# A change to a kernel

A Trainium2 kernel in Tile. Each change is traced through the code before it is run; then its result is given, and at the end why.

## The inputs

From the reference program:

~~~python
D_MODEL = 1024
BATCH = 1
SEQ = 2048
DEPTH = 1
MIX_WIDTH = D_MODEL
FOURIER_WIDTH = MIX_WIDTH // 2
FOURIER_GROUPS = 8
FOURIER_GROUP_DIM = FOURIER_WIDTH // FOURIER_GROUPS
HYENA_WIDTH = MIX_WIDTH - FOURIER_WIDTH
HYENA_ORDER = 2
SHORT_CONV = 3
POS_BANDS = 16
POS_EMB_DIM = 1 + 2 * POS_BANDS
FILTER_HIDDEN = 64
FILTER_INNER_LAYERS = 2
N_DIRECTIONS = 2
IN_WIDTH = FOURIER_WIDTH + (HYENA_ORDER + 1) * HYENA_WIDTH
D_FF = 4 * D_MODEL
DECAY_TARGET = 1e-2
FAST_DECAY_PCT = 0.3
SLOW_DECAY_PCT = 1.5
MAX_DECAY = math.log(DECAY_TARGET) / FAST_DECAY_PCT
MIN_DECAY = math.log(DECAY_TARGET) / SLOW_DECAY_PCT
EPS = 1e-5
kernel_name = 'hybrid_fnet_hyena_parallel_block'
_drawn_inputs = setup_inputs
def setup_inputs(seed: int = 0) -> dict:
    key = jax.random.key(seed)
    ks = jax.random.split(key, 20)
    f32 = jnp.float32
    def nrm(k, shape, scale):
        return jax.random.normal(k, shape, f32) * scale
    def gain(k, shape):
        return 1.0 + 0.02 * jax.random.normal(k, shape, f32)
    return {
        'x': jax.random.normal(ks[0], (BATCH, SEQ, D_MODEL), f32),
        'g_mix': gain(ks[1], (DEPTH, D_MODEL)),
        'w_in': nrm(ks[2], (DEPTH, D_MODEL, IN_WIDTH), D_MODEL ** -0.5),
        'conv_w': nrm(ks[3], (DEPTH, SHORT_CONV, (HYENA_ORDER + 1) * HYENA_WIDTH), SHORT_CONV ** -0.5),
        'conv_b': nrm(ks[4], (DEPTH, (HYENA_ORDER + 1) * HYENA_WIDTH), 0.01),
        'filt_w0': nrm(ks[5], (DEPTH, POS_EMB_DIM, FILTER_HIDDEN), POS_EMB_DIM ** -0.5),
        'filt_b0': nrm(ks[6], (DEPTH, FILTER_HIDDEN), 0.1),
        'filt_w_inner': nrm(ks[7], (DEPTH, FILTER_INNER_LAYERS, FILTER_HIDDEN, FILTER_HIDDEN), FILTER_HIDDEN ** -0.5),
        'filt_b_inner': nrm(ks[8], (DEPTH, FILTER_INNER_LAYERS, FILTER_HIDDEN), 0.1),
        'filt_freq': gain(ks[9], (DEPTH, FILTER_HIDDEN)),
        'filt_w_out': nrm(ks[10], (DEPTH, FILTER_HIDDEN, HYENA_ORDER * N_DIRECTIONS * HYENA_WIDTH), FILTER_HIDDEN ** -0.5),
        'long_d': nrm(ks[11], (DEPTH, HYENA_ORDER, HYENA_WIDTH), 0.1),
        'g_fourier': gain(ks[12], (DEPTH, FOURIER_WIDTH)),
        'g_hyena': gain(ks[13], (DEPTH, HYENA_WIDTH)),
        'w_out': nrm(ks[14], (DEPTH, MIX_WIDTH, D_MODEL), MIX_WIDTH ** -0.5),
        'g_mlp': gain(ks[15], (DEPTH, D_MODEL)),
        'w_fc1': nrm(ks[16], (DEPTH, D_MODEL, D_FF), D_MODEL ** -0.5),
        'w_fc2': nrm(ks[17], (DEPTH, D_FF, D_MODEL), D_FF ** -0.5),
        'g_final': gain(ks[18], (D_MODEL,)),
    }
def setup_inputs(seed=0):
    import zlib
    import numpy as np
    out = dict(_drawn_inputs(seed))
    spreads = {}
    factors = {'g_fourier': 5.386, 'g_hyena': 5.459, 'g_mlp': 3.789, 'g_final': 2.909}
    for name, (base, spread) in spreads.items():
        noise = np.random.default_rng([zlib.crc32(name.encode()), seed]).standard_normal(out[name].shape)
        drawn = base * np.exp(spread * noise) if base else spread * noise
        out[name] = __import__('jax').numpy.asarray(drawn.astype(out[name].dtype))
    for name, factor in factors.items():
        out[name] = (out[name] * factor).astype(out[name].dtype)
    return out
~~~

## The kernel

This version passes the check below. Parts that the changes do not touch are left out, as marked.

~~~python
import math
from contextlib import ExitStack
import numpy as np
import concourse.bass as bass
import concourse.tile as tile
from concourse import mybir
from concourse._compat import with_exitstack
F32 = mybir.dt.float32
FR = mybir.dt.float32r
BF16 = mybir.dt.bfloat16
AF = mybir.ActivationFunctionType
ALU = mybir.AluOpType
EPS = 1e-5
MAX_DECAY = math.log(1e-2) / 0.3
MIN_DECAY = math.log(1e-2) / 1.5
TAU = 2.0 * math.pi
MAGIC = 1.5 * 2.0**23
TAU_PARTS = (6.28125, 0.0019350051879882812, 3.019916e-07)
PI_IN = 3.1415925
def _tables():
    f32, f64 = np.float32, np.float64
    tau = 2.0 * np.pi
    T = {}
# ... lines 24 to 50 left out
    for sp in range(2):
# ... lines 52 to 85 left out
    FF = np.zeros((64, 2, 17, 2, 2, 64), f64)
# ... lines 87 to 91 left out
    R = np.zeros((2, 64, 128), f64)
# ... lines 93 to 102 left out
def _fourier_order():
    order = []
    for b in range(2):
        gs = range(4 * b, 4 * b + 4)
        order += [64 * g + k for g in gs for k in range(1, 32)]
        order += [64 * g + k for c in (gs[:2], gs[2:]) for k in (0, 32) for g in c]
        order += [64 * g + 64 - k for g in gs for k in range(1, 32)]
    return order
P = 128
NT = 16
ORDER = ("m1", "m2", "m6", "m5", "m7", "m3", "m4")
@with_exitstack
def hybrid_block(ctx: ExitStack, tc: tile.TileContext, A, out):
    nc = tc.nc
    DRAM, PSUM = bass.MemoryType.DRAM, bass.MemoryType.PSUM
    dram = ctx.enter_context(tc.tile_pool(name="dram", bufs=1, space=DRAM))
    def scratch(name, shape):
        return dram.tile(shape, F32, tag=name, name=name)
# ... lines 121 to 131 left out
    cpool = ctx.enter_context(tc.tile_pool(name="cpool", bufs=1))
    ps = ctx.enter_context(tc.tile_pool(name="ps", bufs=2, space=PSUM))
    small = ctx.enter_context(tc.tile_pool(name="small", bufs=8))
    def pool(name, side="left"):
        return tc.tile_pool(name=name, bufs=1, side=side, reuse_waits="tile")
    def pa(nm):
        return ps.tile([P, 512], F32, tag="a", name=nm, bufs=8)
    def load(pl, tag, shape, src, bufs=1):
        t = pl.tile(shape, F32, tag=tag, name=tag, bufs=bufs)
        nc.sync.dma_start(t, src)
        return t
    ident = load(cpool, "ident", [P, P], A["ident"])
    gmix = load(cpool, "gmix", [P, 8], A["g_mix"])
    ones = cpool.tile([P, P], F32, tag="ones", name="ones")
    nc.vector.memset(ones, 1.0)
    def split(hi, lo, src, scale=None, eng=None):
        if scale is None:
            nc.scalar.copy(hi, src)
            (eng or nc.vector).tensor_sub(lo, src, hi)
        else:
            nc.scalar.mul(hi, src, scale)
            nc.vector.scalar_tensor_tensor(out=lo, in0=src, scalar=scale, in1=hi, op0=ALU.mult, op1=ALU.subtract)
    def mm3(o, lh, ll, rh, rl, start, stop, more=False):
        nc.tensor.matmul(o, lhsT=lh, rhs=rh, start=start, stop=False, skip_group_check=more)
        nc.tensor.matmul(o, lhsT=lh, rhs=rl, start=False, stop=False, skip_group_check=more)
        nc.tensor.matmul(o, lhsT=ll, rhs=rh, start=False, stop=stop, skip_group_check=more)
    def rsqrt(v, pl, nm, keep=None):
        s, r = (pl.tile(list(v.shape), F32, tag=f"{a}_{nm}", name=f"{a}_{nm}") for a in ("sq", "rc"))
        q = pl.tile(list(v.shape), F32, tag=f"nw_{nm}{keep or ''}", name=f"nw_{nm}", bufs=keep)
# ... lines 161 to 172 left out
    def rms(src, width, junk, nm, keep=None):
        ssq = small.tile([P, 1], F32, tag="ssq", name=f"ssq_{nm}")
        nc.scalar.activation(junk, src, AF.Square, accum_out=ssq)
        v = small.tile([P, 1], F32, tag="var", name=f"v_{nm}")
        nc.vector.tensor_scalar(out=v, in0=ssq, scalar1=1.0 / width, scalar2=EPS, op0=ALU.mult, op1=ALU.add)
        return rsqrt(v, small, "s", keep)
    def transposed(src, nm):
        for b in (0, 4):
            pt = pa(f"pt_{nm}")
            for k in range(4):
                nc.tensor.transpose(pt[:, 128 * k : 128 * k + 128], src[:, 128 * (b + k) : 128 * (b + k) + 128], ident)
            yield b, pt.rearrange("p (k t) -> p k t", k=4)
    x_t = A["x"].rearrange("(p t) d -> p t d", t=NT)
    def fourier_weights(wp):
# ... lines 187 to 189 left out
        for k in range(9):
            if k < 8:
# ... lines 192 to 195 left out
                wt[k] = wp.tile([P, 4, 128], F32, tag="wt", name="wt", bufs=2)
                nc.scalar.copy(wt[k], p.rearrange("p (c d) -> p c d", c=4))
            if k:
# ... lines 199 to 201 left out
                wr = wp.tile([P, 512], F32, tag="wr", name="wr", bufs=2)
# ... lines 203 to 205 left out
    def filter_hidden(fh):
# ... lines 207 to 210 left out
        for half in range(2):
            cur = {}
            for layer in range(3):
                for q in (2 * half, 2 * half + 1):
# ... lines 215 to 218 left out
                    a = fh.tile([P, 512], F32, tag="arg", name="arg", bufs=2)
                    nc.vector.tensor_scalar(out=a, in0=p, scalar1=fb[:, layer : layer + 1], scalar2=fb[:, 3:4], op0=ALU.add, op1=ALU.mult)
                    n = fh.tile([P, 512], F32, tag="turn", name="turn")
# ... lines 222 to 226 left out
                    if layer < 2:
                        cur[q] = fh.tile([P, 512], F32, tag="hid", name="hid", bufs=2)
# ... lines 229 to 231 left out
                    emb = fh.tile([P, 8, P], F32, tag="emb", name="emb", bufs=2)
# ... lines 233 to 239 left out
    def weights_in(wp, sets, stage):
        w = {}
        for h, s in enumerate(sets):
            src = wfd if s < 0 else A["w_in"][:, (1536, 512, 1024)[s] : (1536, 512, 1024)[s] + 512]
            for k in range(8):
                hi, lo = (wp.tile([P, 512], FR, tag=f"{n}{h}{k}", name=f"{n}{h}{k}") for n in ("wh", "wl"))
                pl, tag, bufs = stage[(8 * h + k) % len(stage)]
                if tag != "xt":
                    t = pl.tile([P, 512], F32, tag=tag, name="st", bufs=bufs)
                    nc.sync.dma_start(t, src[128 * k : 128 * k + 128, :])
                elif k % 2 == 0:
                    two = pl.tile([P, 2, 512], F32, tag=tag, name="st2", bufs=bufs)
# ... lines 252 to 261 left out
    def project(ip, fx, cps, sets, uf):
# ... lines 263 to 265 left out
        def fetch(i):
            if uf is None and i < NT:
                t = order[i]
                xts[t] = fx.tile([P, 1024], F32, tag="xt", name="xt", bufs=2)
                for c in (slice(0, 512), slice(512, 1024)) if i == 0 else (slice(0, 1024),):
                    nc.sync.dma_start(xts[t][:, c], x_t[:, t, c])
        def norm(t, xt):
            junk = xt if t == 15 else ip.tile([P, 1024], BF16, tag="junk", name="junk")
            rx[t] = rms(xt, 1024, junk, "x", NT)
        def front(t):
            xh = ip.tile([P, 8, P], FR, tag="xh", name="xh", bufs=2)
            xl = ip.tile([P, 8, P], FR, tag="xl", name="xl", bufs=2)
            xc = ip.tile([P, 8, P], F32, tag="xc", name="xc", bufs=2)
# ... lines 279 to 290 left out
        def convolve(t, h, s, p, r):
            cp, cw = cps[h], cws[s]
            def term(j, tag, bufs):
                m = cp.tile([P, 512], F32, tag=f"{tag}_{h}", name=tag, bufs=bufs)
                nc.vector.scalar_tensor_tensor(out=m, in0=p, scalar=r, in1=cw[:, j, :], op0=ALU.mult, op1=ALU.mult)
                return m
            def neighbour(j, d):
                full = cp.tile([P, 512], F32, tag=f"m2_{h}", name="full")
                nc.scalar.mul(full, p, r)
                m = cp.tile([P, 512], F32, tag=f"nb{j}_{h}", name="nb")
# ... lines 301 to 309 left out
            def finish(acc, m, tt):
                nc.vector.tensor_add(acc, acc, m)
                nc.sync.dma_start(gd[s][:, tt, :], acc)
# ... lines 313 to 335 left out
        after = [[i + 1] if h == 0 and i < 15 else [] for i, h in parts]
        if uf is not None:
            after[1:3] = [], [2]
        for at, (i, h) in enumerate(parts):
# ... lines 340 to 366 left out
            if at % 2:
                yield
    def turned(dst, c, src):
        nc.vector.transpose(dst.rearrange("p c f e -> p c e f")[:, 8 * c : 8 * c + 8], src)
    def fourier(fp, uf, e1f, ffs):
        groups = [(0,)] + [(f, f + 1) for f in range(1, 17, 2)]
        G = fp.tile([P, 128, 32, 2], F32, tag="Gf", name="Gf")
# ... lines 374 to 379 left out
        def rows(i):
            n, p = len(groups[i]), pa("pf2")
            neg = fp.tile([P, 2, P], F32, tag="neg", name="neg", bufs=2)[:, 0:n]
# ... lines 383 to 398 left out
            sb = fp.tile([P, 2, 2, 62], F32, tag="sb", name="sb", bufs=2)[:, 0:n]
            nc.scalar.copy(sb, v[:, :, 132:256].rearrange("p s (c j) -> p s c j", c=2))
            row = fp.tile([P, 2, 388], F32, tag="row", name="row", bufs=2)[:, 0:n]
            def part(c, w):
                return row[:, :, c : c + 2 * w].rearrange("p s (c j) -> p s c j", c=2)
# ... lines 404 to 412 left out
    def filters(ctx, tp, fx, fp, gp, zp, zzs, norms, emb, wo, e1k, f2, dk8, tabs):
        e1h, e1l = (fp.tile([P, P], FR, tag=n, name=n) for n in ("e1h", "e1l"))
        split(e1h, e1l, e1k)
        longd = fp.tile([P, 8], F32, tag="longd", name="longd")
# ... lines 417 to 419 left out
        class Unit:
            def __init__(self, ct, n):
                self.ct, self.n = ct, n
            def generate(self, q):
                if q == 0:
                    i = units.index(self)
                    if i in (1, 4):
                        k = zp.tile([P, 2, 8, 32, 16], FR, tag="zz", name="k")
                        self.k = [k[:, j] for j in range(2)]
                    else:
                        self.k = [(sp if i in (2, 5, 7) else fp).tile([P, 8, 32, 16], FR, tag=n, name=n) for n in ("kh", "kl")]
                    self.acc = fp.tile([P, 4, 128], F32, tag="acc", name="acc", bufs=2)
# ... lines 432 to 438 left out
                for i in range(4):
                    nc.tensor.matmul(
                        p[:, 128 * i : 128 * i + 128], lhsT=emb[:, 4 * q + i, :], rhs=wo[:, self.n, 128 * self.ct : 128 * self.ct + 128], start=True, stop=True
                    )
                k4 = fp.tile([P, 4, 128], F32, tag="kt", name="kt", bufs=2)
                nc.vector.tensor_mul(k4, p.rearrange("p (l c) -> p l c", l=4), dec)
                if q == 0:
                    self.k0 = fp.tile([1, 128], F32, tag="k0", name="k0", bufs=2)
                    nc.vector.tensor_copy(self.k0, k4[0:1, 0, :])
                hi, lo = (t.rearrange("p c l j -> p l c j")[:, 4 * q : 4 * q + 4] for t in self.k)
                split(hi, lo, k4.rearrange("p l (c j) -> p l c j", c=8), None, nc.gpsimd if q % 2 and self is not units[7] else nc.vector)
                if q == 0:
                    nc.scalar.square(self.acc, k4)
                else:
                    sq = fp.tile([P, 4, 128], F32, tag="sqr", name="sqr", bufs=2)
# ... lines 454 to 458 left out
            def normalise(self):
                i = units.index(self)
                p = pa("psum_k")
                nc.tensor.matmul(p[:, 0:1], lhsT=self.acc[:, 0, :], rhs=ones[:, 0:1], start=True, stop=True)
                v = fp.tile([P, 1], F32, tag="vk", name="vk", bufs=2)
                nc.vector.tensor_scalar(out=v, in0=p[:, 0:1], scalar1=EPS, scalar2=None, op0=ALU.add)
                self.sc = rsqrt(v, fp, "k", 8)
                self.dk = fp.tile([P, 1], F32, tag="dk", name="dk", bufs=2)
                nc.vector.tensor_scalar(out=self.dk, in0=v, scalar1=self.sc, scalar2=longd[:, i : i + 1], op0=ALU.mult, op1=ALU.mult)
                if self.n:
                    both = fp.tile([P, 1], F32, tag="both", name="both", bufs=2)
                    nc.vector.tensor_scalar(out=both, in0=self.sc, scalar1=units[i - 4].sc, scalar2=None, op0=ALU.mult)
                    self.diag = fp.tile([P, 128], F32, tag="diag", name="diag")
                    nc.scalar.mul(self.diag, ident, both)
            def skip(self):
                p = pa("pdk")[0:1, 0:128]
                nc.tensor.matmul(p, lhsT=self.dk, rhs=ident, start=True, stop=False)
                nc.tensor.matmul(p, lhsT=ones[0:1, 0:1], rhs=self.k0, start=False, stop=True)
                hi, lo = (t[0:1, :, 0, :] for t in self.k)
                k0 = p.rearrange("p (c j) -> p c j", c=8)
                nc.scalar.copy(hi, k0)
                nc.vector.tensor_sub(lo, k0, hi)
                if self.n:
                    p = pa("pdiag")
                    nc.tensor.matmul(p[:, 0:128], lhsT=ones, rhs=self.diag, start=True, stop=True)
                    nc.scalar.copy(norms[:, self.ct], p[:, 0:128])
            def scale(self, q, eng):
                z = zzs[0][:, 4 * q : 4 * q + 4, 128 * self.ct : 128 * self.ct + 128]
                eng.tensor_mul(z, z, norms[:, self.ct : self.ct + 1, :].broadcast_to([P, 4, 128]))
            def stage1(self, c):
                if c == 0 and self is units[7]:
                    self.G = fp.tile([P, 64, 32, 2], F32, tag="kh", name="Gk")
                elif c == 0:
                    self.G = gp.tile([P, 64, 32, 2], F32, tag="Gk", name="Gk")
                p = pa("pk1")
                mm3(p, e1h, e1l, self.k[0][:, c], self.k[1][:, c], True, True)
                turned(self.G, c, p.rearrange("p (l c e) -> p c e l", c=8, e=2))
            def stage2(self, q):
                p = pa("pk2")
                for j in range(4):
                    nc.tensor.matmul(p[:, 128 * j : 128 * j + 128], lhsT=f2[:, 4 * q + j, :], rhs=self.G[:, :, 4 * q + j], start=True, stop=True)
                if q % 2 == 0:
                    self.ks = sp.tile([P, 8, 128], F32, tag="ks", name="ks", bufs=3)
                nc.scalar.copy(self.ks[:, 4 * (q % 2) : 4 * (q % 2) + 4, :], p.rearrange("p (f c) -> p f c", f=4))
                if q % 2:
                    dst = kd[self.ct][self.n].rearrange("h p s x -> (p s) h x")[:, :, 512 * q - 512 : 512 * q + 512]
                    nc.sync.dma_start(dst, self.ks.rearrange("p (h f) c -> p h (f c)", h=1).broadcast_to([P, 2, 1024]))
        units = [Unit(ct, n) for n in range(2) for ct in range(4)]
        decs = {}
        def decay(k):
            if k < 32:
                u, q = units[k // 4], 8 * (k % 4)
                pl, tag = (fx, "xt") if k >= 8 and k % 2 else (fp, "dec")
                decs[k] = pl.tile([P, 8, 128], F32, tag=tag, name="dec", bufs=2)
                nc.sync.dma_start(decs[k], A["decay"][u.ct][:, q : q + 8, :])
        for u in units[:2]:
            for q in range(8):
# ... lines 516 to 520 left out
                yield
        sp = ctx.enter_context(pool("spectra", "right"))
        GENERATE = [(3, 5, 7, 7, 9, 11, 13, 15)] * 5 + [(7, 8, 9, 10, 11, 12, 13, 15)]
        LOAD = {(5, 0): 0, (5, 8): 1, (6, 0): 2, (6, 8): 3}
        SCALE = {(6, 5): 0, (6, 6): 1, (6, 8): 2, (6, 9): 3, (6, 10): 4, (6, 11): 5, (7, 10): 6, (7, 12): 7}
        LAST = ((), (), (), (), (), (0, 1, 2), (3, 4, 5), (6, 7))
        for i, u in enumerate(units):
            new = units[i + 1] if i < 7 else None
            def others(step):
# ... lines 530 to 533 left out
                if (i, step) == (6, 5):
                    tabs.append(tp.tile([P, 32, P], F32, tag="emb", name="f2h"))
                    for f in range(0, 32, 8):
                        nc.sync.dma_start(tabs[0][:, f : f + 8], A["f2"][:, f : f + 8])
                if (i, step) in LOAD:
                    cs = slice(128 * LOAD[i, step], 128 * LOAD[i, step] + 128)
                    if not zzs:
                        zzs.append(zp.tile([P, NT, 512], F32, tag="zz", name="zz"))
# ... lines 542 to 561 left out
    def hyena(hp, wp, rp, zz, e1, b1, f2, a2, work):
        def big(nm):
            return (rp if nm == "W" else wp).tile([P, 64, 32, 2], F32, tag=nm, name=nm, bufs=1 if nm == "W" else 2)
        class Block:
            def __init__(self, n, ct):
                self.n, self.ct = n, ct
                self.cs = slice(128 * ct, 128 * ct + 128)
                self.y, self.ahead = {}, {}
            def load(self):
                self.xg = hp.tile([P, NT, 128], F32, tag="xg", name="xg", bufs=2)
                nc.sync.dma_start(self.xg, gd[1 + self.n][:, :, self.cs])
            def spectrum(self, q):
                if self is blocks[7] and q > 3:
                    if q == 4:
                        self.room = rp.tile([P, 4, 2, 4, 128], F32, tag="W", name="ks4")
                    ks = self.room[:, q - 4]
                else:
                    ks = hp.tile([P, 2, 4, 128], F32, tag="ks", name="ks", bufs=4)
                src = kd[self.ct][self.n].rearrange("h p s x -> (h p) s x")[:, :, 512 * q : 512 * q + 512]
                nc.sync.dma_start(ks.rearrange("p s f c -> p s (f c)"), src)
                if q == 0:
                    nc.scalar.copy(ks[64:65, 0, 0, :], ks[64:65, 1, 0, :])
                    for h in (0, 64):
                        nc.gpsimd.memset(ks[h : h + 1, 1, 0, :], 0.0)
                return ks
            def first(self, c):
                if c == 0:
                    self.G = big("G")
                p = pa("pz1")
                lo = 128 * self.ct + 16 * c
                for sp in range(2):
                    nc.tensor.matmul(p[:, 256 * sp : 256 * sp + 256], lhsT=e1[:, sp, :], rhs=zz[:, :, lo : lo + 16], start=True, stop=True)
                turned(self.G, c, p.rearrange("p (l c e) -> p c e l", c=8, e=2))
            def second(self, q):
                ks = self.ahead.pop(q) if q in self.ahead else self.spectrum(q)
                p = pa("pz2")
                for j in range(4):
                    nc.tensor.matmul(p[:, 128 * j : 128 * j + 128], lhsT=f2[:, 4 * q + j, :], rhs=self.G[:, :, 4 * q + j], start=True, stop=True)
                p3 = p.rearrange("p (f c) -> p f c", f=4)
                zs = hp.tile([P, 4, 128], F32, tag="zs", name="zs", bufs=4)
                nc.scalar.mul(zs[0:64], p3[64:128], -1.0)
                nc.scalar.copy(zs[64:128], p3[0:64])
                y = hp.tile([P, 4, 128], F32, tag="y", name="y", bufs=5)
                nc.vector.tensor_mul(y, p3, ks[:, 0])
                nc.gpsimd.tensor_mul(zs, zs, ks[:, 1])
                (nc.gpsimd if q in ((0, 1) if self is blocks[7] else (0, 1, 2, 3)) else nc.vector).tensor_add(y, y, zs)
                self.y[q] = y
            def inverse(self, q):
                if q == 0:
                    self.V = big("V")
                p = pa("pv")
                for j in range(4):
                    nc.tensor.matmul(p[:, 128 * j : 128 * j + 128], lhsT=a2[:, 4 * q + j, :], rhs=self.y[q][:, j, :], start=True, stop=True)
                nc.scalar.copy(self.V[:, :, 4 * q : 4 * q + 4].rearrange("p c f e -> p f c e"), p.rearrange("p (f c e) -> p f c e", f=4, e=2))
            def turn(self, c):
                if c == 0:
                    self.W = big("G" if self is blocks[6] else "W")
                turned(self.W, c, self.V.rearrange("p c f e -> p c e f")[:, 8 * c : 8 * c + 8])
            def gate(self, q):
                p = pa("pb")
                for sp in range(2):
                    h = slice(64 * sp, 64 * sp + 64)
                    rows = self.W[:, :, 16 * sp + 4 * q : 16 * sp + 4 * q + 4].rearrange("p c l e -> p l c e")
                    nc.tensor.matmul(p[h], lhsT=b1[:, h], rhs=rows, start=True, stop=True)
                nc.vector.tensor_mul(
                    zz[:, 4 * q : 4 * q + 4, self.cs], p.rearrange("p (t c) -> p t c", t=4), self.xg[:, 4 * q : 4 * q + 4, :]
                )
        LAG = 3
        TURNS = ((0,), (1,), (2, 3), (4, 5), (6, 7))
        LAST = ((0,), (1, 2), (3, 4), (5, 6), (7,))
        FIRSTS = ((0, 1), (2, 3), (4,), (5,), (6,), (7,), (), ())
        blocks = [Block(n, ct) for n in range(2) for ct in range(4)]
        for k in range(4):
            blocks[0].ahead[k] = blocks[0].spectrum(k)
            nc.sync.dma_start(a2[:, 8 * k : 8 * k + 8], A["a2"][:, 8 * k : 8 * k + 8])
        for c in range(8):
            blocks[0].first(c)
        for i in range(8):
            cur, old, older, new = (blocks[j] if 0 <= j < 8 else None for j in (i, i - 1, i - 2, i + 1))
            for q in range(8):
                if new and q == 7:
                    new.ahead[0] = new.spectrum(0)
                cur.second(q)
                if older and q == 1:
                    for k in range(4):
                        older.gate(k)
# ... lines 648 to 669 left out
                if new:
                    for c in FIRSTS[q]:
                        new.first(c)
        old, older = blocks[7], blocks[6]
        for q in range(8 - LAG, 8):
            old.inverse(q)
# ... lines 676 to 692 left out
    class Out:
        def __init__(self, wp, zp, zz, gy):
            self.wp, self.zp, self.zz, self.gy, self.w, self.begun = wp, zp, zz, gy, [], {}
            self.raw, self.r = {}, {}
        def load(self, hp, k):
            self.raw[k] = hp.tile([P, 2, 4, 128], F32, tag="ks", name="ost", bufs=4).rearrange("p s f c -> p (s f c)")
            nc.sync.dma_start(self.raw[k], A["w_out"][128 * k : 128 * k + 128, :])
        def weights(self, hp, k):
            if k not in self.raw:
                self.load(hp, k)
            if k % 2 == 0:
                n = "GVGV"[k // 2]
                self.pair = self.wp.tile([P, 32, 128], F32, tag=n, name=n, bufs=2).bitcast(FR).rearrange("p (n f) c -> p n (f c)", n=4)
            hi, lo = (self.pair[:, 2 * (k % 2) + j, :] for j in range(2))
            split(hi, lo, self.raw[k], self.gy[:, k : k + 1])
            self.w.append((hi, lo))
        def fourier_rows(self, t, pl, tag, bufs, late=None):
            yf = pl.tile([P, 4, P], F32, tag=tag, name="yf", bufs=bufs)
            if late is not None:
                nc.scalar.copy(yf[:, 0, 0:1], late)
            src = yfd.rearrange("(b q) f c -> q f b c", b=2)
            dst = yf.rearrange("p (b n) c -> p b (n c)", b=2)
            nc.sync.dma_start(dst[0:64], src[:, t, :, 0:256])
            nc.sync.dma_start(dst[64:128], src[:, 16 - t, :, 132:388] if t else src[:, 16, :, 0:256])
            return yf.rearrange("p n c -> p (n c)")
        def parts(self, yn, yh, yl, t=0):
            pt = pa("pt_y")
            for k in range(4):
                nc.tensor.transpose(pt[:, 128 * k : 128 * k + 128], yn[:, 128 * k : 128 * k + 128], turn if t else ident)
            split(yh, yl, pt.rearrange("p (k t) -> p k t", k=4))
            return yh, yl
        def norms(self, hp):
            for t in tokens[0:2]:
                junk = hp.tile([P, 512], BF16, tag="yjunk", name="yjunk")
                self.r[t] = rms(self.zz[:, t, :], 512, junk, "h")
        def multiply(self, p, parts, g, h):
            cols = slice(512 * h, 512 * h + 512)
            for k in range(4):
                w = self.w[4 * g + k]
                mm3(p, parts[0][:, k, :], parts[1][:, k, :], w[0][:, cols], w[1][:, cols], g == 0 and k == 0, g == 1 and k == 3)
        def ahead(self, hp, late):
# ... lines 734 to 737 left out
            for y in rows:
                junk = hp.tile([P, 512], BF16, tag="yjunk", name="yjunk")
                nc.scalar.mul(y, y, rms(y, 512, junk, "f"))
            yield
            for t, yn in zip(tokens, rows):
                fronts.append(self.parts(yn, *(hp.tile([P, 4, P], F32, tag="y", name=n, bufs=5).bitcast(FR) for n in ("yh", "yl")), t))
            yield
            for t, f in zip(tokens, fronts):
                self.begun[t] = [pa("po") for _ in range(2)]
                for h in range(2):
                    self.multiply(self.begun[t][h], f, 0, h)
                yield
    tokens = [8 * blk + j + 4 * h for blk in range(2) for j in range(4) for h in range(2)]
    def project_out(op, work, rp, b):
        quarter = [P, 4, P]
        for tag, shape, dt, bufs in (
# ... lines 754 to 760 left out
            ("es1", quarter, F32, 1),
            *((f"ea{h}{n}", quarter, FR, 1) for n in ("m1", "m2") for h in "hl"),
            ("oyn", [P, 512], F32, 2),
            ("oyf", quarter, F32, 2),
# ... lines 765 to 767 left out
        ):
            op.tile(shape, dt, tag=tag, name=tag, bufs=bufs)
        def front(t):
            r = []
            for g in range(2):
                if g == 0 and t in work.begun:
                    r.append(None)
                    continue
                y = work.zz[:, t, :] if g else work.fourier_rows(t, op, "oyf", 2)
                yn = op.tile([P, 512], F32, tag="oyn", name="oyn", bufs=2)
                yh, yl = (op.tile([P, 4, P], FR, tag=n, name=n, bufs=4) for n in ("oyh", "oyl"))
                nc.scalar.mul(yn, y, work.r[t] if g and t in work.r else rms(y, 512, yn, "fh"[g]))
                r.append(work.parts(yn, yh, yl, 0 if g else t))
            return r
        def back(t, f, z):
            xt = op.tile([P, 1024], F32, tag="oxt", name="oxt", bufs=2)
            nc.sync.dma_start(xt, x_t[:, t, :])
            x2 = op.tile([P, 1024], F32, tag="ox2", name="ox2", bufs=2)
# ... lines 786 to 796 left out
        def rows_up(x2, wait=()):
            hm = op.tile([P, 1024], F32, tag="hm", name="hm")
            r = rms(x2, 1024, hm, "m")
            nc.vector.scalar_tensor_tensor(out=hm, in0=x2, scalar=r, in1=gml, op0=ALU.mult, op1=ALU.mult)
            for t in wait:
                nc.scalar.copy(t[:, 0:4:2, 0:1], hm[:, 0:2].rearrange("p (k f) -> p k f", k=2))
            dst = op.tile([P, 8, P], F32, tag="raw", name="raw", bufs=3)
            for b, pt in transposed(hm, "m"):
                nc.scalar.copy(dst[:, b : b + 4], pt)
            return dst
        def combine(blk, j, left, right):
            b11, b21, b12, b22 = left[:, 0:4], left[:, 4:8], right[:, 0:4], right[:, 4:8]
            t1, t2, t3, t4 = (op.tile([P, 4, P], F32, tag="tb", name=n, bufs=4) for n in ("t1", "t2", "t3", "t4"))
            eng = nc.vector if 4 * blk + j == 7 else nc.gpsimd
            eng.tensor_sub(t1, b12, b11)
            eng.tensor_sub(t2, b22, t1)
            eng.tensor_sub(t3, b22, b12)
            eng.tensor_sub(t4, b21, t2)
            for n, src in {"m1": b11, "m2": b21, "m3": b22, "m4": t4, "m5": t1, "m6": t2, "m7": t3}.items():
                nc.sync.dma_start(bd[blk][n][:, :, 128 * j : 128 * j + 128], src)
        fronts, old, left = [front(t) for t in tokens[0:3]], None, None
        early = {}
        for i in range(NT + 1):
            if i == 11:
                wa, wb = fc1_weights(rp, 0, 0, old[:, 0:1])
                a11, a12 = wa[:, 0:4], wa[:, 4:8]
                sums = [op.tile([P, 4, P], F32, tag=f"es{j}", name=f"es{j}") for j in range(2)] + [a11, a12]
                for n, src in (("m1", a11), ("m2", a12), ("m5", sums[0]), ("m6", sums[1])):
                    if n == "m5":
                        fc1_sums(nc.gpsimd, wa, wb, sums)
                    early[n] = [op.tile([P, 4, P], FR, tag=f"ea{h}{n}", name=f"ea{h}{n}") for h in "hl"]
                    split(*early[n], src, None, nc.gpsimd)
            if i == 15:
                zf = work.zp.tile([P, NT, 512], FR, tag="zz", name="zf")
                for n, j in (("m1", 0), ("m2", 8)):
                    b[n] = zf[:, j : j + 4], zf[:, j + 4 : j + 8]
                    fc1_tokens(b, 0, n)
            if i < NT:
                x2 = back(tokens[i], *fronts.pop(0))
            else:
                begun = [pa("p1u"), pa("p1m")]
                for p, n in zip(begun, ("m1", "m2")):
                    fc1_product(p, early[n], b[n], True)
                following = fc1_weights(rp, 1, 1)
                ahead = {}
                for n, tag, src in (("m1", "oyn", following[0][:, 0:4]), ("m2", "oyf", following[0][:, 4:8])):
                    ahead[n] = [op.tile([P, 4, P], FR, tag=tag, name=f"eb{h}{n}", bufs=2) for h in "hl"]
                    split(*ahead[n], src)
                for n, tag in (("m5", "G"), ("m6", "V"), ("m3", "G"), ("m7", "V")):
                    t = work.wp.tile([P, 32, 128], F32, tag=tag, name=f"b{n}", bufs=2).bitcast(FR).rearrange("p (n f) c -> p n (f c)", n=8)
# ... lines 847 to 851 left out
            if i == 1:
                gml = load(op, "gml", [P, 1024], A["g_mlp"].broadcast_to([P, 1024]))
            if old is not None:
                up = rows_up(old, [b[n][0] for n in ("m5", "m6", "m7")] if i == NT else ())
                if i % 2:
                    left = up
                else:
                    with tc.high_priority(offset=450 if i == NT else 0):
                        combine(*divmod((i - 1) // 2, 4), left, up)
            old = x2
        with tc.high_priority(offset=500):
            for n in ("m5", "m6"):
                fc1_split(b, n)
        begun += [pa(f"p1{n}") for n in "vum"]
        for p, n in zip(begun[3:], ("m1", "m2")):
            fc1_product(p, ahead[n], b[n], True)
        fc1_product(begun[2], early["m5"], b["m5"], True)
        m1, c = (t.rearrange("p k f -> p (k f)") for t in sums[0:2])
        nc.scalar.copy(m1, begun[0])
        fc1_activate(c, begun[1], m1, nc.scalar, 0, "m1")
        fc1_product(begun[0], early["m6"], b["m6"], False)
        return (wa, wb), following, begun
    w1v = A["w_fc1"].rearrange("(k p) f -> p k f", p=P)
    def fc1_weights(rp, f, pair, late=None):
        r = []
        for j, i in enumerate((f, f + 16)):
            t = rp[:, 2 * pair + j, :].rearrange("p (k f) -> p k f", k=8)
            if late is not None:
                nc.scalar.copy(t[:, 0, 0:1], late)
            nc.sync.dma_start(t, w1v[:, :, 128 * i : 128 * i + 128])
            r.append(t)
        return r
    def fc1_load(b, blk, n):
        nc.sync.dma_start(b[n][1].bitcast(F32), bd[blk][n])
    def fc1_split(b, n, eng=None):
        hi, lo = b[n]
        for k in (slice(0, 2), slice(2, 4)):
            split(hi[:, k], lo[:, k], lo[:, k].bitcast(F32), None, eng)
    def fc1_tokens(b, blk, n):
        fc1_load(b, blk, n)
        fc1_split(b, n)
    def fc1_product(p, a, b, start):
        for k in range(4):
            mm3(p, a[0][:, k, :], a[1][:, k, :], b[0][:, k, :], b[1][:, k, :], start and k == 0, k == 3, not start)
    def fc1_sums(eng, wa, wb, s):
        a11, a12, a21, a22 = wa[:, 0:4], wa[:, 4:8], wb[:, 0:4], wb[:, 4:8]
        eng.tensor_add(s[0], a21, a22)
        eng.tensor_sub(s[1], s[0], a11)
        eng.tensor_sub(s[2], a11, a21)
        eng.tensor_sub(s[3], a12, s[1])
    def fc1_activate(c, p, other, queue, f, n):
# ... lines 903 to 906 left out
        if f < 31:
            if other is not None:
                nc.scalar.activation(c, c, AF.Relu)
            nc.scalar.square(c, c)
# ... lines 911 to 914 left out
    def fc1_store(c, queue, f, n):
        blk, f = divmod(f, 16)
        queue.dma_start(ad[blk][n][f], c)
    w2v = A["w_fc2"].rearrange("(f p) d -> p f d", p=P)
    left, right = slice(0, 512), slice(512, 1024)
    def fc2_rows(blk, n, g):
        f, f2 = slice(2 * g, 2 * g + 2), slice(2 * g + 16, 2 * g + 18)
        b = {
            "m1": w2v[:, f, left],
            "m2": w2v[:, f2, left],
            "m3": w2v[:, f2, right],
            "m4": td[:, f, 2],
            "m5": td[:, f, 0],
            "m6": td[:, f, 3],
            "m7": td[:, f, 1],
        }
        return ad[blk][n][f].rearrange("f p t -> p f t"), b[n]
    def fc2_product(p, j, a, b, start):
        tk = slice(128 * j, 128 * j + 128)
        for g in range(2):
            mm3(p, a[0][:, g, tk], a[1][:, g, tk], b[0][:, g, :], b[1][:, g, :], start and g == 0, g == 1, not start)
    def fc1(mp, rp, zp, b, first, following, begun):
        def weights(wa, wb, step):
            a = {}
            a11, a12, a22 = wa[:, 0:4], wa[:, 4:8], wb[:, 4:8]
            def put(n, src, eng=None):
                a[n] = [mp.tile([P, 4, P], FR, tag=f"a{h}", name=f"a{h}{n}", bufs=9) for h in "hl"]
                split(*a[n], src, None, eng)
            if step == 0:
                s = None, None, a11, a12
            else:
                if step > 1:
                    put("m1", a11)
                    put("m2", a12, nc.gpsimd)
                s = [mp.tile([P, 4, P], F32, tag="sa", name=f"s{j}", bufs=4) for j in range(4)]
                fc1_sums(nc.gpsimd, wa, wb, s)
                put("m6", s[1])
                put("m5", s[0], nc.gpsimd)
            put("m7", s[2])
            put("m3", s[3], nc.gpsimd)
            put("m4", a22, nc.gpsimd)
            return a
        def keep(p, nm):
            t = mp.tile([P, 512], F32, tag="keep", name=nm, bufs=4)
            nc.scalar.copy(t, p)
            return t
        def activate(f, half, h, p, other):
            c = mp.tile([P, 512], F32, tag="c", name="c", bufs=11)
            n = {(0, 0): "m1", (1, 0): "m2", (1, 1): "m4"}.get((half, h))
            fc1_activate(c, p, other, nc.sync if f < 30 else nc.scalar, f, n)
            acts[f, half, h] = c
        def sums(f):
            a11, a12, a21, a22 = (acts.pop((f, *k)) for k in ((0, 0), (1, 0), (0, 1), (1, 1)))
            s1, s2, s4 = (mp.tile([P, 512], F32, tag="c", name=n, bufs=11) for n in ("s1", "s2", "s4"))
            nc.vector.tensor_add(s1, a21, a22)
            nc.vector.tensor_sub(s2, s1, a11)
            nc.vector.tensor_sub(a21, a11, a21)
            nc.vector.tensor_sub(s4, a12, s2)
            for n, t in (("m6", s2), ("m5", s1), ("m3", s4), ("m7", a21)):
                fc1_store(t, nc.sync if f < 30 else nc.scalar, f, n)
        acts = {}
        mp.tile([P, 512], F32, tag="c", name="c", bufs=11)
        mp.tile([P, 512], F32, tag="keep", name="keep", bufs=4)
        for h in "hl":
            mp.tile([P, 4, P], FR, tag=f"a{h}", name=f"a{h}", bufs=9)
        mp.tile([P, 4, P], F32, tag="sa", name="sa", bufs=4)
        b["m4"] = [mp.tile([P, 4, 512], FR, tag=f"b{h}m4", name=f"b{h}m4") for h in "hl"]
        with tc.high_priority(offset=700):
            fc1_load(b, 0, "m4")
            old, nxt = None, weights(*first, 0)
        with tc.high_priority(offset=200):
            for n in ("m7", "m4", "m3"):
                fc1_split(b, n)
        acts[0, 0, 0] = mp.tile([P, 512], F32, tag="c", name="c0", bufs=11)
        nc.sync.dma_start(acts[0, 0, 0], ad[0]["m1"][0])
        for i in range(33):
            def use(p, a, n, start, step):
                if n in a:
                    fc1_product(p, a[n], b[n], start)
                if step == 15:
                    fc1_tokens(b, 1, n)
            if i < 32:
                a = nxt
                if i < 31:
                    nxt = weights(*(fc1_weights(rp, (i + 1) % 16, 1 - i % 2) if i else following), i + 1)
                pu, pm = (pa("p1u"), pa("p1m")) if i > 1 else begun[3 * i : 3 * i + 2]
                use(pu, a, "m1", True, i)
                if i:
                    m1 = keep(pu, "km1")
            if old:
                use(old["u"], old["a"], "m4", False, i - 1)
                activate(i - 1, 1, 0, old["u"], None)
            if i < 32:
                use(pm, a, "m2", True, i)
                if i:
                    activate(i, 0, 0, pm, m1)
            if old:
                use(old["v"], old["a"], "m3", False, i - 1)
                activate(i - 1, 0, 1, old["v"], old["u2"])
                sums(i - 1)
            if i < 32:
                use(pu, a, "m6", False, i)
                with tc.high_priority(offset=0 if i else 400):
                    u2 = keep(pu, "ku2")
                pv = pa("p1v") if i else begun[2]
                use(pv, a, "m5", True, i)
                use(pu, a, "m7", False, i)
                u3 = keep(pu, "ku3")
                activate(i, 1, 1, pv, u3)
                old = {"u": pu, "v": pv, "a": a, "u2": u2}
        zf = zp.tile([P, 8, 2, 512], FR, tag="zz", name="zf")
        fc2_begun = {}
        for i, n in enumerate(("m1", "m2")):
            parts = []
            for j, v in enumerate(fc2_rows(0, n, 0)):
                t = rp[:, 2 * i + j, :].rearrange("p (f c) -> p f c", f=2)
                nc.sync.dma_start(t, v)
                parts.append((zf[:, 4 * i + 2 * j], zf[:, 4 * i + 2 * j + 1]))
                split(*parts[j], t)
            fc2_begun[n] = [pa("p2" + "um"[i]) for _ in range(4)]
            for j, p in enumerate(fc2_begun[n]):
                fc2_product(p, j, *parts, True)
        return fc2_begun
    def fc2(mp, blk, gfin, begun):
        out_t = out.rearrange("(p t) d -> p t d", t=NT)
        todo = {
            "m1": ("u", True, (0, 0)),
            "m2": ("m", True, (0, 0)),
            "m6": ("u", False, (0, 1)),
            "m5": ("v", True, (1, 1)),
            "m3": ("v", False, (0, 1)),
            "m7": ("u", False, (1, 1)),
# ... lines 1047 to 1049 left out
        if begun:
            steps = [(0, n, e) for e in range(2) for n in ("m1", "m2")] + steps[4:]
        held, raws, parts, acc = {}, {}, {}, {}
        def fetch(k):
            if k < len(steps) and not (begun and k < 2):
                g, n, e = steps[k]
                raws[k] = [load(mp, tag, [P, 2, 512], v, bufs) for (tag, bufs), v in zip((("ra", 10), ("rb", 11)), fc2_rows(blk, n, 2 * g + e))]
        def prepare(k):
            if k in raws:
                parts[k] = []
                for side, t in zip("ab", raws.pop(k)):
                    hl = [mp.tile([P, 2, 512], FR, tag="q", name=f"q{side}{h}{steps[k][1]}", bufs=16) for h in "hl"]
                    split(*hl, t)
                    parts[k].append(hl)
        def residual(t0):
            for t in range(t0, t0 + 4):
                acc[t] = load(mp, "acc", [P, 1024], x2d[:, 8 * blk + t, :], 12)
        junk = mp.tile([P, 1024], BF16, tag="mjunk", name="mjunk")
        def finish(i):
            t = acc[i]
            r = rms(t, 1024, junk, "o")
            nc.vector.scalar_tensor_tensor(out=t, in0=t, scalar=r, in1=gfin, op0=ALU.mult, op1=ALU.mult)
            nc.sync.dma_start(out_t[:, 8 * blk + i, :], t)
        ssq = {}
        def squares(i, c):
            s = small.tile([P, 1], F32, tag="ssq", name="ssq_l")
            nc.scalar.activation(junk[:, c], acc[i][:, c], AF.Square, accum_out=s)
            nc.gpsimd.tensor_mul(acc[i][:, c], acc[i][:, c], gfin[:, c])
            return s
        def finish_last(i):
            s, v = squares(i, left), small.tile([P, 1], F32, tag="var", name="v_l")
            nc.vector.tensor_add(s, s, ssq[i])
            nc.vector.tensor_scalar(out=v, in0=s, scalar1=1.0 / 1024, scalar2=EPS, op0=ALU.mult, op1=ALU.add)
            r = rsqrt(v, small, "s")
            for c, queue in ((right, nc.scalar), (left, nc.sync)):
                t = acc[i][:, c]
                if queue is nc.scalar:
                    nc.scalar.mul(t, t, r)
                else:
                    nc.vector.tensor_scalar(out=t, in0=t, scalar1=r, scalar2=None, op0=ALU.mult)
                queue.dma_start(out_t[:, 8 * blk + i, c], t)
        def use(k, j):
            g, n, e = steps[k]
            bank, start, (rows, cols) = todo[n]
            if k in parts:
                if start and e == 0:
                    held[bank, j] = pa(f"p2{bank}")
                fc2_product(held[bank, j], j, *parts[k], start and e == 0)
            else:
                held[bank, j] = begun[n][j]
            if e == 0:
                return
            i = j + 4 * rows
            t = acc[i][:, 512 * cols : 512 * cols + 512]
            nc.vector.tensor_add(t, t, held[bank, j])
            if g == 3 and blk == 1 and i in (6, 7):
                if n == "m7":
                    ssq[i] = squares(i, right)
                elif n == "m4":
                    finish_last(i)
            elif g == 3 and n in ("m3", "m4"):
                finish(i)
        AHEAD = 8
        with tc.high_priority(offset=300):
            for k in range(5 if begun else 4):
                fetch(k)
# ... lines 1116 to 1136 left out
    def run(*steps):
        live = list(steps)
        while live:
            live = [g for g in live if next(g, live) is not live]
    fxs = ctx.enter_context(ExitStack())
    fx = fxs.enter_context(pool("fx"))
    with pool("ip") as ip, pool("cp1") as cp1:
        with pool("cp0", "right") as cp0:
            run(project(ip, fx, (cp0, cp1), (1, 2), None), filter_hidden(cp0), fourier_weights(cp0))
        zstack, tabs, early = (ctx.enter_context(ExitStack()) for _ in range(3))
        zp = zstack.enter_context(pool("zp", "right"))
        uf = zp.tile([P, NT, 512], F32, tag="zz", name="uf")
# ... lines 1149 to 1152 left out
        def second_weights(room, tiles):
            rows = A["w_fc2"].rearrange("(h f p) d -> p h f d", h=2, p=P)
            room = room.rearrange("p f c -> p (f c)").rearrange("p (n h d) -> p n h d", n=2, h=2)
            for f, tile_f in enumerate(tiles):
                t = room[:, f % 2]
                nc.scalar.copy(t[:, 0, 0:1], uf[:, tile_f, 0:1])
                nc.sync.dma_start(t, rows[:, :, f, :])
                b11, b12, b21, b22 = (t[:, h, 512 * e : 512 * e + 512] for h in range(2) for e in range(2))
# ... lines 1161 to 1166 left out
        def tables():
# ... lines 1168 to 1171 left out
            got.append(cpool.tile([8, 128], F32, tag="dk8", name="dk8"))
            for n in range(2):
                nc.sync.dma_start(got[-1][4 * n : 4 * n + 4, :], A["long_d"].rearrange("a (c n) j -> n (a c) j", n=2)[n])
            f2, emb = (pl.tile([P, 32, P], F32, tag=n, name=n) for pl, n in ((tp, "f2"), (tp, "emb")))
# ... lines 1176 to 1185 left out
            for f in (1, 5, 9, 11, 13, 15):
# ... lines 1187 to 1191 left out
                t = fx.tile([P, n, 2, P], F32, tag="xt" if n > 2 else "st", name="ff", bufs=6 - n)
# ... lines 1193 to 1200 left out
    norms = early.enter_context(pool("norms", "right")).tile([P, 4, 128], F32, tag="norms", name="norms")
# ... lines 1202 to 1214 left out
    zz, = zzs
    b1 = load(tabs.enter_context(pool("tabs2", "right")), "b1", [P, P], A["b1"])
    with pool("raws") as rp:
        with pool("wts") as wp:
# ... lines 1219 to 1222 left out
            raws = rp.tile([P, 32, 128], F32, tag="W", name="W").rearrange("p (n f) c -> p n (f c)", n=4)
# ... lines 1224 to 1229 left out
    with pool("fc2") as mp:
        mp.tile([P, 2, 512], F32, tag="ra", name="ra", bufs=10)
        mp.tile([P, 2, 512], F32, tag="rb", name="rb", bufs=11)
        mp.tile([P, 2, 512], FR, tag="q", name="q", bufs=16)
        mp.tile([P, 1024], BF16, tag="mjunk", name="mjunk")
        mp.tile([P, 1024], F32, tag="gfin", name="gfin")
        mp.tile([P, 1024], F32, tag="acc", name="acc", bufs=12)
# ... lines 1237 to 1239 left out
def kernel(**inputs):
# ... lines 1241 to 1268 left out
    for name, a in arrays.items():
        a = np.ascontiguousarray(a)
        feed[f"in_{name}"] = a
        A[name] = nc.dram_tensor(f"in_{name}", a.shape, mybir.dt.from_np(a.dtype), kind="ExternalInput").ap()
    out = nc.dram_tensor("out_0", (2048, 1024), F32, kind="ExternalOutput").ap()
# ... lines 1274 to 1278 left out
~~~

## The check

Each version is built for the chip and then run in the instruction-level simulator with its race detector on. The run must end, and the outputs must be finite and agree with the reference within bounds. A version can fail by a data race, a semaphore race, a deadlock, NaN or inf, wrong values, a read of memory that it has not written, or a refusal by the build. The simulator fills memory that was never written with NaN and refuses most reads of bytes that still belong to an earlier tile. Tile gives a tile its slot at its first write; tiles of one tag take their slots in the order in which the code first writes them, while other ready work may be reordered; a deadlock over slots is found when the kernel is built.

## Change 1, to the kernel above

~~~diff
--- before.py
+++ after.py
@@ -584,14 +584,26 @@
                     for h in (0, 64):
                         nc.gpsimd.memset(ks[h : h + 1, 1, 0, :], 0.0)
                 return ks
-            def first(self, c):
-                if c == 0:
-                    self.G = big("G")
-                p = pa("pz1")
-                lo = 128 * self.ct + 16 * c
-                for sp in range(2):
-                    nc.tensor.matmul(p[:, 256 * sp : 256 * sp + 256], lhsT=e1[:, sp, :], rhs=zz[:, :, lo : lo + 16], start=True, stop=True)
-                turned(self.G, c, p.rearrange("p (l c e) -> p c e l", c=8, e=2))
+            def first(self, s):
+                if s == 0:
+                    self.G, self.z1 = big("G"), {}
+                for sp, c in ((0, s), (1, s - 1)):
+                    if not 0 <= c < 8:
+                        continue
+                    p = pa("pz1") if sp == 0 else self.z1[c][0]
+                    h, lo = slice(64 * sp, 64 * sp + 64), 128 * self.ct + 16 * c
+                    m = nc.tensor.matmul(p[:, 256 * sp : 256 * sp + 256], lhsT=e1[h, sp, :], rhs=zz[h, :, lo : lo + 16], start=True, stop=True)
+                    if sp == 0:
+                        self.z1[c] = p, m
+                    else:
+                        tc.add_manual_dep(
+                            m.ins,
+                            self.z1[c][1].ins.name,
+                            mybir.DependencyInfo(mybir.DependencyClass.Sync, mybir.DependencyReason.DATA),
+                            reason="halves of the partitions into one bank",
+                        )
+                if s:
+                    turned(self.G, s - 1, self.z1.pop(s - 1)[0].rearrange("p (l c e) -> p c e l", c=8, e=2))
             def second(self, q):
                 ks = self.ahead.pop(q) if q in self.ahead else self.spectrum(q)
                 p = pa("pz2")
@@ -629,13 +641,13 @@
         LAG = 3
         TURNS = ((0,), (1,), (2, 3), (4, 5), (6, 7))
         LAST = ((0,), (1, 2), (3, 4), (5, 6), (7,))
-        FIRSTS = ((0, 1), (2, 3), (4,), (5,), (6,), (7,), (), ())
+        FIRSTS = ((0, 1), (2, 3), (4,), (5,), (6,), (7,), (8,), ())
         blocks = [Block(n, ct) for n in range(2) for ct in range(4)]
         for k in range(4):
             blocks[0].ahead[k] = blocks[0].spectrum(k)
             nc.sync.dma_start(a2[:, 8 * k : 8 * k + 8], A["a2"][:, 8 * k : 8 * k + 8])
-        for c in range(8):
-            blocks[0].first(c)
+        for s in range(9):
+            blocks[0].first(s)
         for i in range(8):
             cur, old, older, new = (blocks[j] if 0 <= j < 8 else None for j in (i, i - 1, i - 2, i + 1))
             for q in range(8):
@@ -954,9 +966,10 @@
             put("m3", s[3], nc.gpsimd)
             put("m4", a22, nc.gpsimd)
             return a
-        def keep(p, nm):
+        def keep(p, nm, i):
             t = mp.tile([P, 512], F32, tag="keep", name=nm, bufs=4)
-            nc.scalar.copy(t, p)
+            with tc.high_priority(offset=400 if i in (0, 15, 16, 17) else 0):
+                nc.scalar.copy(t, p)
             return t
         def activate(f, half, h, p, other):
             c = mp.tile([P, 512], F32, tag="c", name="c", bufs=11)
@@ -1000,7 +1013,7 @@
                 pu, pm = (pa("p1u"), pa("p1m")) if i > 1 else begun[3 * i : 3 * i + 2]
                 use(pu, a, "m1", True, i)
                 if i:
-                    m1 = keep(pu, "km1")
+                    m1 = keep(pu, "km1", i)
             if old:
                 use(old["u"], old["a"], "m4", False, i - 1)
                 activate(i - 1, 1, 0, old["u"], None)
@@ -1014,12 +1027,11 @@
                 sums(i - 1)
             if i < 32:
                 use(pu, a, "m6", False, i)
-                with tc.high_priority(offset=0 if i else 400):
-                    u2 = keep(pu, "ku2")
+                u2 = keep(pu, "ku2", i)
                 pv = pa("p1v") if i else begun[2]
                 use(pv, a, "m5", True, i)
                 use(pu, a, "m7", False, i)
-                u3 = keep(pu, "ku3")
+                u3 = keep(pu, "ku3", i)
                 activate(i, 1, 1, pv, u3)
                 old = {"u": pu, "v": pv, "a": a, "u2": u2}
         zf = zp.tile([P, 8, 2, 512], FR, tag="zz", name="zf")
~~~

### Trace

1. Hunks in order.
   - `first(c)` becomes `first(s)`. It touches PSUM tag `a` (8 banks), `e1`, `zz`, tag `G`, and a new dict `self.z1`. Each chunk's two matmuls now contract 64 partitions each and sit one step apart, with a manual dependency between them.
   - `FIRSTS` gains `(8,)` at q = 6.
   - The prologue runs `first(s)` for s = 0..8.
   - `keep(p, nm, i)` takes the step, and its copy gets offset 400 for i in 0, 15, 16, 17. Tag `keep` has 4 slots.
   - Three calls of `keep` pass `i`, and the old `with` around `ku2` goes.

2. `first` by hand.
   - s = 0: `self.G, self.z1 = big("G"), {}`. The pair (0, 0) takes a new `pz1` and writes columns 0:256; the pair (1, -1) is skipped; `if s:` is false.
   - s = 1: (0, 1) takes a new bank. (1, 0) takes `self.z1[0][0]`, writes columns 256:512, and `turned(self.G, 0, ...)` pops chunk 0.
   - s = 4: chunk 4 opens, chunk 3 closes.
   - s = 8: (0, 8) is skipped, (1, 7) closes chunk 7, and `turned` gets 7.

   Chunks 0..7 are each written in both halves before their turn, so no PSUM column is read unwritten. `lo` uses `c` in both halves, so columns 16c..16c+15 agree with the old code. The prologue's range(9) covers 0..8, and `FIRSTS` lists 0,1 | 2,3 | 4 | 5 | 6 | 7 | 8. G is therefore complete by q = 6, before the next block's `second(0)`.

3. Operands. `lhsT=e1[h, sp, :]` is 64 partitions by 128 columns. `rhs=zz[h, :, lo : lo + 16]` is 64 partitions by 16*16 = 256 columns. The output is 128 partitions by 256 fp32 = 1 KiB of a 2 KiB bank. Both inputs start at 0 or 64, which are row tile positions, and the output starts at partition 0. The shapes are legal.

4. Does dropping half of the contraction change the values? The old code summed 128 partitions per `sp`; the new one sums only half `sp`. Equality needs `e1[:, sp, :]` to be zero outside half `sp`. The body that fills the table is left out, so the printed index structure is the only evidence.
   - `turned(..., "p (l c e) -> p c e l", c=8, e=2)` on 512 columns gives l = 32. Columns 256*sp onward hold l = 16*sp + t.
   - `gate` goes back with `p[h]`, `lhsT=b1[:, h]`, and W rows `16 * sp + 4 * q`. Output partitions 64*sp..64*sp+63 come only from l in 16*sp..16*sp+15.
   - That output lands in `zz` at the same partitions, and the second-order block's `first` reads it there.

   The partition half is thus part of the l index: sample (partition 64*sp + r, t) belongs to l = 16*sp + t. A forward transform for l in group `sp` draws on samples of that group only, which are the partitions `h`. The rows of `e1[:, sp, :]` outside `h` would multiply samples of the other l group and must be zero. The change agrees with the inverse that is printed; the table itself is not visible.

5. Two row tiles, one bank. The Trainium skill's PSUM page says different row tiles may not access one PSUM bank at the same time, and that software must synchronise them. K = 64 at partitions 0 and at 64 are different row tiles, and both halves of a chunk share a bank. Queue order alone would leave a collision. The new code calls `tc.add_manual_dep(m.ins, self.z1[c][1].ins.name, ... DependencyClass.Sync ...)`. Which way does the edge run? The first argument is the later matmul and the second names the earlier one. The related `issue_after` adds an edge "to `ins` from each instruction the block traces", so the from side is the follower. The later half waits for the earlier half, and no cycle arises with the write-after-write order of the same bank. The class is Sync, so the wait is on completion rather than queue position.

6. Other overlaps on the TensorE queue. In a mid step s = 4 the neighbours are sp 0 of chunk 4 (new bank), sp 1 of chunk 3 (chunk 3's bank), then at s = 5 sp 0 of chunk 5 (another bank) and sp 1 of chunk 4. Adjacent matmuls of different row tiles hit different banks. The only same-bank pair of row tiles is the one with the dependency. A recycled bank is rewritten only after `turned` has read it, and `turned` follows both matmuls. The 128-row matmuls around them (`pz2`, `pv`, `pb`) use their own tiles, hence their own banks.

7. Flags. Both halves use `start=True, stop=True`. The second clears the bank's bits, not its data; columns 0:256 keep their values and nothing accumulates on them later. The old code also put two starts in one bank, and the rule about clearing bits only makes this harmless.

8. Do banks run out now that a chunk stays open? The widest gap is s = 1 at q = 0 to s = 2 at q = 1. Between them come `pz2`, four `pb`, probably a `pv` from the partly omitted lines, then `pz1` for chunk 2. That is 7 tiles beside the open one, 8 in all. If another tile were hidden there, would it block? The closing matmul of chunk 1 needs no new slot and depends only on `e1`, `zz` and its own bank, so it can be scheduled while the next first write waits. The bank is then freed by `turned`. No slot cycle follows.

9. Data in `zz`. Block 4 (i = 3's `new`) reads columns 0:128, which block 0 gated at i = 2, q = 1. Moving one half later by a step keeps it after that write, and block 4's own gate of those columns comes two blocks later. Both reads carry tile dependencies.

10. `keep`. At i = 0 the call for `km1` is guarded by `if i`, so only `ku2` and `ku3` run, both now at 400. At i = 15..17 all three are raised. Live copies: `km1` until `activate(i, 0, 0)`, `ku3` until `activate(i, 1, 1)`, `ku2` until the next trip's `activate(i - 1, 0, 1)`. At most ku2(i-1), km1(i) and the preceding ku3 overlap, within 4 slots. First writes of the tag stay in code order. Could a raised ScalarE copy at i = 16 sit ahead of the split it needs? The copy depends on the product, which depends on the split of `b[n]`, so it is not ready before that split has been scheduled. The priority alters order among ready work only. Every call site passes three arguments.

11. Weighing. The riskiest new access is the second half-matmul into the bank its partner wrote from another row tile; the Sync edge to the first matmul closes it. The next is the unseen zero halves of `e1`, supported by `gate`'s half-to-l mapping. Residual risk lies in how the builder lowers a same-engine Sync edge. No printed line leads to a fault, so the forecast is a pass.

Verdict before the run: it passes the check (chance of passing: 80 in 100).

### Result

The version failed with a data race.

~~~text
PsumBankConflict: PSUM bank conflict (core 0): PE WRITE(pz1_5735) and the earlier PE WRITE(pz1_5735) both use PSUM bank 0, partitions 0-31, and nothing orders them: the earlier instruction is PE instruction #2554 and engine PE is only synchronized with PE instructions through #2529. PSUM collision: two Tensor Engine matmuls from different row tiles (stationary operands at SBUF partitions 0 and 64, tiling mode 64x128) write the same PSUM bank quadrant (partitions 0-127 and 0-127) without ordering. The PE array runs different row tiles of one tiling mode concurrently; on trn2 this is NRT error 1004 (PSUM_COLLISION) at 4 or more fp32 columns per matmul and silently wrong sums at 1-2 columns.
Prior Instruction I-5736 :  PE Matmult wait:S[Activation_49]>=470 out=[dt.float32@pz1_5735_set:[[512, 128], [1, 256]]] in=[dt.float32@zz_5233_set:[[8192, 64], [512, 16], [1, 16]], dt.float32@e1z_2591_set:[[256, 64], [1, 128]]] start_tensor_calc=True stop_tensor_calc=True tile_size=(64, 128) tile_position=(0, 0) 
Current Instruction I-5739 :  PE Matmult out=[dt.float32@pz1_5735_set+256:[[512, 128], [1, 256]]] in=[dt.float32@zz_5233_set+524288:[[8192, 64], [512, 16], [1, 16]], dt.float32@e1z_2591_set+16512:[[256, 64], [1, 128]]] start_tensor_calc=True stop_tensor_calc=True tile_size=(64, 128) tile_position=(64, 0)  update:S[PE_49]+=3
~~~

## Trying a fix

I-5736 is chunk 0's sp 0 matmul, row tile (0, 0); I-5739 is its sp 1 matmul, row tile (64, 0), written to `pz1_5735` from column 256. Both use bank 0. PE is synchronized only through #2529, while I-5736 is #2554, and I-5739 prints no wait. `tc.add_manual_dep`, on which step 5 relied, thus left only queue order between two TensorE writes; `lhsT=e1[h, sp, :]` made them different row tiles. A repair that keeps the two row tiles in one bank must supply a real wait or an explicit drain after the first half. Separate tiles per half would need a merge before `turned`, which reads one tile. A one-element ScalarE copy from column 0 to column 256 instead reads the first half's output and writes a word that the second half overwrites, so both links cross engines and need no new slot.

~~~diff
--- before.py
+++ after.py
@@ -591,18 +591,12 @@
                     if not 0 <= c < 8:
                         continue
-                    p = pa("pz1") if sp == 0 else self.z1[c][0]
+                    p = pa("pz1") if sp == 0 else self.z1[c]
                     h, lo = slice(64 * sp, 64 * sp + 64), 128 * self.ct + 16 * c
-                    m = nc.tensor.matmul(p[:, 256 * sp : 256 * sp + 256], lhsT=e1[h, sp, :], rhs=zz[h, :, lo : lo + 16], start=True, stop=True)
+                    nc.tensor.matmul(p[:, 256 * sp : 256 * sp + 256], lhsT=e1[h, sp, :], rhs=zz[h, :, lo : lo + 16], start=True, stop=True)
                     if sp == 0:
-                        self.z1[c] = p, m
-                    else:
-                        tc.add_manual_dep(
-                            m.ins,
-                            self.z1[c][1].ins.name,
-                            mybir.DependencyInfo(mybir.DependencyClass.Sync, mybir.DependencyReason.DATA),
-                            reason="halves of the partitions into one bank",
-                        )
+                        self.z1[c] = p
+                        nc.scalar.copy(p[0:1, 256:257], p[0:1, 0:1])
                 if s:
-                    turned(self.G, s - 1, self.z1.pop(s - 1)[0].rearrange("p (l c e) -> p c e l", c=8, e=2))
+                    turned(self.G, s - 1, self.z1.pop(s - 1).rearrange("p (l c e) -> p c e l", c=8, e=2))
             def second(self, q):
                 ks = self.ahead.pop(q) if q in self.ahead else self.spectrum(q)
~~~

The copy must wait for the sp 0 matmul, and the sp 1 matmul must wait for the copy, so the two row tiles are ordered through ScalarE's semaphore. The second half has `start=True` and overwrites column 256, so values stay the same. No tile is added. The risks are a changed schedule, with an open bank held a little longer, and the unseen zero halves of the table, which the race may have hidden. Neither points to a definite fault. Chance of passing: 83 in 100.

The patched version passed the check.

The run confirms that the ScalarE copy orders the two halves and that the values hold with 64-partition contractions; the patched version was not run on a chip. The patch cures the fault. It gives up TensorE running ahead of ScalarE at each closing half; matmuls of different chunks may still overlap in other banks. The `keep` priorities passed with it but were not tested alone. No other printed place shows the same slip.

## Why change 1 failed

The rule that decides is on the Trainium skill's PSUM page: different row tiles may not access one bank at the same time, and software must synchronise them. Disjoint columns do not help.

Before the change each matmul of `first` contracted all 128 partitions, as `lhsT=e1[:, sp, :]` shows. Both writes into a bank then came from one row position, and queue order was enough.

By the message, a chip would raise error 1004, since each half writes 256 fp32 columns.

The trace in hindsight. Step 5 found the right hazard and the right rule, then closed it wrongly: "The class is Sync, so the wait is on completion rather than queue position." It read a wait out of the name of an enum. Tile leaves two TensorE accesses to one bank in queue order, and nothing printed shows a same-engine Sync edge becoming a semaphore wait. Step 11 repeats the error in "the Sync edge to the first matmul closes it"; it named the lowering of that edge as residual risk and still forecast a pass at 80.

Step 6 rightly found that the only same-bank pair of row tiles is the one with the dependency, but it leaned on step 5 for that pair's order. Placing other matmuls between the halves, as the staggered steps do, does not supply a completion wait either.

Step 8 assumes a `pv` from omitted lines; the failure does not turn on that count. Step 4's inference about `e1` agrees with the patched version, which keeps the half contractions and passes.

To carry over. When matmuls from different row tiles of one tiling mode write one PSUM bank quadrant, look for an explicit drain or a real completion wait between them, such as another engine's access to that bank that waits for the first matmul and that the second waits for; do not count queue order or a manual dependency between two TensorE instructions as that wait.
